# A change to a kernel

A Trainium2 kernel in raw Bass. Each change is traced through the code before it is run; then its result is given, and at the end why.

## The inputs

From the reference program:

~~~python
D_MODEL = 2048
BATCH = 1
SEQ = 256
DEPTH = 1
N_META = 16
BLOCK = 128
PAD = BLOCK - N_META
ATT_WIDTH = D_MODEL // 2
ATT_HEAD_DIM = 64
ATT_Q_HEADS = ATT_WIDTH // ATT_HEAD_DIM
ATT_KV_HEADS = 2
ATT_GROUP = ATT_Q_HEADS // ATT_KV_HEADS
ATT_KV_WIDTH = ATT_KV_HEADS * ATT_HEAD_DIM
WINDOW = 128
ROPE_THETA = 10000.0
RET_WIDTH = D_MODEL - ATT_WIDTH
RET_HEAD_DIM = 256
RET_HEADS = RET_WIDTH // RET_HEAD_DIM
MIX_WIDTH = ATT_WIDTH + RET_WIDTH
SPLITS = [ATT_WIDTH,
          ATT_WIDTH + ATT_KV_WIDTH,
          ATT_WIDTH + 2 * ATT_KV_WIDTH,
          ATT_WIDTH + 2 * ATT_KV_WIDTH + RET_WIDTH,
          ATT_WIDTH + 2 * ATT_KV_WIDTH + 2 * RET_WIDTH,
          ATT_WIDTH + 2 * ATT_KV_WIDTH + 3 * RET_WIDTH]
IN_COLS = ATT_WIDTH + 2 * ATT_KV_WIDTH + 4 * RET_WIDTH
PEER_HEADS = 8
PEER_N_KEYS = 128
PEER_N_EXPERTS = PEER_N_KEYS * PEER_N_KEYS
PEER_D_KEY = 256
PEER_HALF = PEER_D_KEY // 2
PEER_TOPK = 16
PEER_TOKEN_BLOCK = 128
LN_EPS = 1e-5
def setup_inputs(seed: int = 0) -> dict:
    key = jax.random.key(seed)
    ks = jax.random.split(key, 16)
    nrm = lambda k, shape: jax.random.normal(k, shape, jnp.float32)
    x = nrm(ks[0], (BATCH, SEQ, D_MODEL))
    meta_tokens = nrm(ks[1], (N_META, D_MODEL))
    ln_in_g = 1.0 + 0.02 * nrm(ks[2], (D_MODEL,))
    ln_in_b = 0.02 * nrm(ks[3], (D_MODEL,))
    beta = DEEPNORM_BETA
    col_scale = jnp.concatenate([
        jnp.ones((ATT_WIDTH + ATT_KV_WIDTH,), jnp.float32),
        jnp.full((ATT_KV_WIDTH,), beta, jnp.float32),
        jnp.ones((2 * RET_WIDTH,), jnp.float32),
        jnp.full((RET_WIDTH,), beta, jnp.float32),
        jnp.ones((RET_WIDTH,), jnp.float32)])
    w_in = nrm(ks[4], (DEPTH, D_MODEL, IN_COLS)) * (D_MODEL ** -0.5) * col_scale
    att_sinks = 0.5 * nrm(ks[5], (DEPTH, ATT_Q_HEADS))
    w_out = nrm(ks[6], (DEPTH, MIX_WIDTH, D_MODEL)) * (MIX_WIDTH ** -0.5) * beta
    ln_mix_g = 1.0 + 0.02 * nrm(ks[7], (DEPTH, D_MODEL))
    ln_mix_b = 0.02 * nrm(ks[8], (DEPTH, D_MODEL))
    peer_wq = nrm(ks[9], (DEPTH, D_MODEL, PEER_HEADS * PEER_D_KEY)) * (D_MODEL ** -0.5)
    peer_subkeys = nrm(ks[10], (DEPTH, PEER_HEADS, 2, PEER_N_KEYS, PEER_HALF)) * (PEER_HALF ** -0.5)
    peer_u = nrm(ks[11], (DEPTH, PEER_N_EXPERTS, D_MODEL)) * (D_MODEL ** -0.5)
    peer_v = nrm(ks[12], (DEPTH, PEER_N_EXPERTS, D_MODEL)) * beta
    ln_ffn_g = 1.0 + 0.02 * nrm(ks[13], (DEPTH, D_MODEL))
    ln_ffn_b = 0.02 * nrm(ks[14], (DEPTH, D_MODEL))
    return {"x": x, "meta_tokens": meta_tokens, "ln_in_g": ln_in_g, "ln_in_b": ln_in_b,
            "w_in": w_in, "att_sinks": att_sinks, "w_out": w_out,
            "ln_mix_g": ln_mix_g, "ln_mix_b": ln_mix_b,
            "peer_wq": peer_wq, "peer_subkeys": peer_subkeys, "peer_u": peer_u, "peer_v": peer_v,
            "ln_ffn_g": ln_ffn_g, "ln_ffn_b": ln_ffn_b}
def setup_inputs(seed=0):
    import zlib
    import numpy as np
    out = dict(_drawn_inputs(seed))
    spreads = {}
    factors = {'att_sinks': 8.0, 'ln_ffn_g': 2.779, 'ln_ffn_b': 2.788}
    for name, (base, spread) in spreads.items():
        noise = np.random.default_rng([zlib.crc32(name.encode()), seed]).standard_normal(out[name].shape)
        drawn = base * np.exp(spread * noise) if base else spread * noise
        out[name] = __import__('jax').numpy.asarray(drawn.astype(out[name].dtype))
    for name, factor in factors.items():
        out[name] = (out[name] * factor).astype(out[name].dtype)
    return out
~~~

## The kernel

This version passes the check below. Parts that the changes do not touch are left out, as marked.

~~~python
import math
from contextlib import ExitStack
import concourse.bass as bass
from concourse import mybir
F32 = mybir.dt.float32
F32R = mybir.dt.float32r
U32 = mybir.dt.uint32
ALU = mybir.AluOpType
ACT = mybir.ActivationFunctionType
AX = mybir.AxisListType
P = 128
D = 2048
KC = D // P
META = 16
TILES = 2
TOK = TILES * P
KEYS = META + TOK
GCOLS = 512
QK = 2
LOADS = KC // QK
LATE = 3 * LOADS // 4
NRAW, NSPLIT = 4, 6
STAGES = 3
AQ_HEADS, AHD = 16, 64
RET_HEADS, RHD = 4, 256
COL_AK = AQ_HEADS * AHD
COL_RET = COL_AK + 4 * AHD
LN_EPS = 1e-5
ALPHA = 2.0 ** 0.25
NEG = -1e30
NORM_TILES = (TILES, 1, TILES, TILES)
PH, TOPK, NKEY = 8, 16, 128
PICKS = PH * TOPK
PARTS = PH
SLOTS = (8, 4)
OCT = 8
TURNS = TOPK // OCT
GROUP = 4
PAIR = GROUP // 2
BANKS = 4
GRID_BANKS = 2
ROUNDS = P // (BANKS * GROUP)
FILLS = BANKS * 2
POOL_FILLS = (3, 7)
HOT_SLOTS = 3
V_RAW, V_SPLIT = 4, 2
C_ROPE_A = 0
C_ROPE_R = C_ROPE_A + 3 * 64
C_MASK = C_ROPE_R + 3 * 256
C_DECAY = C_MASK + 144 + 256
C_END = C_DECAY + RET_HEADS * 2 * TOK
def projection_groups():
    groups = [("aq", 0, 512, (0, 1)), ("aq", 512, 512, (0, 1)), ("akv", COL_AK, 256, (0, 1, 2))]
    width = RET_HEADS * RHD
    for pair in range(2):
        for n, kind in enumerate(("rq", "rk", "rv", "rg")):
            groups.append((kind, COL_RET + n * width + pair * 512, 512,
                           (0, 1) if kind in ("rq", "rg") else (0, 1, 2)))
    return groups
GROUPS = projection_groups()
def schedule():
    turn = lambda g: [("turn", g, b) for b in GROUPS[g][3]]
    rope = lambda g: [("rope", g, b) for b in GROUPS[g][3]]
    copy = lambda g: [("copy", g, b) for b in GROUPS[g][3]]
    att = [(g, t) for g in range(2) for t in range(TILES)]
    s = [("ln", "in"), ("proj", 0), ("ln", "meta")] + turn(0) + [("proj", 1)] + rope(0) + turn(1)
    s += [("proj", 2)] + rope(1) + turn(2) + copy(2) + [("proj", 3)] + rope(2) + turn(3)
    s += [("proj", 4)] + rope(3) + turn(4) + [("attS", *att[0])]
    s += [("proj", 5)] + copy(5) + rope(4) + [("attO", *att[0]), ("attS", *att[1])]
    s += [("proj", 6)] + copy(6) + [("retS", 0), ("attO", *att[1]), ("attS", *att[2]), ("retO", 0)]
    s += [("proj", 7)] + turn(7) + [("retS", 1), ("attO", *att[2]), ("retT", 0), ("attS", *att[3]), ("retO", 1)]
    s += [("proj", 8)] + rope(7) + turn(8) + [("attO", *att[3]), ("retT", 1)]
    s += [("proj", 9)] + rope(8) + copy(9) + [("retS", 2)]
    s += [("proj", 10)] + copy(10) + [("retO", 2)]
    s += [("out", 0, 0, 2), ("retS", 3), ("retT", 2), ("out", 0, 2, 4), ("retO", 3), ("out", 0, 4, LATE)]
    s += [("retT", 3), ("out", 0, LATE, LOADS)]
# ... lines 77 to 85 left out
SCHED = schedule()
class Plan:
    def __init__(self):
# ... lines 89 to 99 left out
        def tile(key, engines):
            self.unit[key] = len(self.readers)
            self.readers.append(tuple(engines))
        for job in SCHED:
# ... lines 104 to 130 left out
            if kind == "rope":
                self.stage[job] = self.stage[("turn", *job[1:])] = len(self.stage_t)
                self.stage_t.append(self.t[job][0])
        self.freed = []
# ... lines 135 to 140 left out
PLAN = Plan()
def build(nc, x, meta, ln_in_g, ln_in_b, w_in, sinks, w_out, ln_mix_g, ln_mix_b, wq, subkeys,
          peer_u, peer_v, ln_ffn_g, ln_ffn_b, consts, ident_c, iota_c, out):
    with ExitStack() as ctx:
        sem = lambda name: ctx.enter_context(nc.semaphore(name))
        def at(name, shape, offset, dt=F32):
            return nc.alloc_sbuf_tensor_at(name, [P] + shape, dt, offset=offset)
        small = lambda name, shape, dt=F32: ctx.enter_context(nc.sbuf_tensor(name, [P] + shape, dt))
        ident = small("ident", [P])
        iota = small("iota", [P])
        stats = small("stats", [TILES, 4, 6])
        mv = small("mv", [TILES, 2])
        rstd = small("rstd", [2, TILES])
        ids = small("ids", [TILES, PICKS], U32)
        gates = small("gates", [TILES, PICKS])
        sink = small("sink", [AQ_HEADS])
        mx = small("mx", [4, 8])
        gn = small("gn", [2, TILES])
        gsum = small("gsum", [2, PH])
        lot = [small(f"lot{i}", [3, BANKS * GROUP]) for i in range(2)]
        idq = small("idq", [2, OCT], U32)
        KB = 1024
        r_stream = -(-nc.sbuf_base // 32) * 32
        r_hT = r_stream + 4 * (4 * TOK + 4 * KEYS + 5 * GCOLS)
        r_work = r_hT + 4 * KC * KEYS
        r_qT = r_work + 8 * KB
        r_rest = r_qT + 8 * KB
        r_hT_lo = r_rest
        r_mix = r_hT_lo + 4 * KC * KEYS
        r_raw = r_mix + 32 * KB
        r_split = r_raw + NRAW * QK * 4 * GCOLS
        r_tab = r_split + NSPLIT * 2 * QK * 4 * GCOLS
# ... lines 173 to 180 left out
        mixT = at("mixT", [KC, TOK], r_mix, F32R)
        mixT_lo = at("mixT_lo", [KC, TOK], r_mix + 16 * KB, F32R)
        w_raw = at("w_raw", [NRAW, QK, GCOLS], r_raw)
        w_hi = at("w_hi", [NSPLIT, QK, GCOLS], r_split, F32R)
# ... lines 185 to 191 left out
        pqT = at("pqT", [2 * PH, TOK], r_mix)
        skT = at("skT", [2 * PH, NKEY], r_mix + 16 * KB)
        subn = at("subn", [4, P], r_mix + 24 * KB)
        work = at("work", [8 * TOK], r_work)
        prob = work[:, :].rearrange("p (h k) -> p h k", h=8)
        qT = at("qT", [8, TOK], r_qT)
        stage = at("stage", [STAGES, GCOLS], r_misc)
        pT = at("pT", [2, 4, P], r_misc + 6 * KB)
        kT = at("kT", [2, KEYS], r_misc + 10 * KB)
        av = at("av", [3, P], r_misc + 10 * KB + 8 * KEYS)
        sT = at("sT", [5 * P], r_misc + 10 * KB + 8 * KEYS + 12 * P)
        gated = at("gated", [TILES, RHD], r_misc + 10 * KB + 8 * KEYS + 32 * P)
        r_tail = r_rest + 4 * NKEY * TOK
        grid = at("grid", [NKEY, TOK], r_rest)
        U = [at(f"U{i}", [D], r) for i, r in enumerate((r_tail, r_tail + 8 * KB, r_hT, r_hT + 8 * KB)
                                                      + (r_rest, r_rest + 8 * KB, r_raw + 16 * KB, r_raw + 24 * KB))]
        hot = [[at(f"hot{e}{i}", [2, PAIR, P], r + 2 * KB * i) for i in range(n)]
               for e, n, r in ((0, 2, r_tail + 16 * KB), (1, HOT_SLOTS, r_tail + 8 * KB))]
        turned = at("turned", [3, P], r_tail + 20 * KB)
        square = at("square", [2, 256], r_tail + 22 * KB)
        alphaI = at("alphaI", [P], r_tail + 20 * KB + 12 * P)
        halves = at("halves", [TILES, 2, PICKS], r_stream + 16 * KB)
        dots = at("dots", [TILES * PICKS], r_hT + 16 * KB)
        v_raw = [at(f"v_raw{i}", [D], r) for i, r in enumerate((r_work, r_qT, r_tail, r_tail + 8 * KB))]
        v_hi = [at(f"v_hi{i}", [D], r, F32R) for i, r in enumerate((r_hT, r_stream))]
        v_lo = [at(f"v_lo{i}", [D], r + 8 * KB, F32R) for i, r in enumerate((r_hT, r_stream))]
        g_hi = at("g_hi", [V_SPLIT, TOK], r_tail + 16 * KB, F32R)
        g_lo = at("g_lo", [V_SPLIT, TOK], r_tail + 18 * KB, F32R)
        gb_last = at("gb_last", [2, D], r_rest)
        result = at("result", [TILES, D], r_rest + 16 * KB)
        h_saved = nc.dram_tensor("h_saved", (TOK, D), F32, kind="Internal").ap()
        def psum(name, dt=F32):
            return ctx.enter_context(nc.psum_tensor(name, [P, 512], dt))
# ... lines 225 to 231 left out
        hi_done = sem("hi_done")
        lo_done = {"pool": sem("lo_done_pool"), "dve": sem("lo_done_dve")}
        w_used = sem("w_used")
        saved, back = sem("saved"), sem("back")
        tables_in = sem("tables_in")
        pj_full = sem("pj_full")
        pj_read = {"dve": sem("pj_read_dve"), "act": sem("pj_read_act")}
        t_full, t_hi = sem("t_full"), sem("t_hi")
        t_read = {"dve": sem("t_read_dve"), "act": sem("t_read_act")}
        d_full, d_read = sem("d_full"), sem("d_read")
        stage_full = sem("stage_full")
        dve_step = sem("dve_step")
        act_step = sem("act_step")
        norm_var, norm_sd = sem("norm_var"), sem("norm_sd")
        ln_part, ln_done = sem("ln_part"), sem("ln_done")
        soft_max, soft_exp, soft_prob = sem("soft_max"), sem("soft_exp"), sem("soft_prob")
        ret_gated = sem("ret_gated")
        gate_ready, keys_taken = sem("gate_ready"), sem("keys_taken")
        gvar, gsd = sem("gvar"), sem("gsd")
        picks_ready = sem("picks_ready")
        fexp_in, fexp_out = sem("fexp_in"), sem("fexp_out")
        def rope_tab(kind, b, n):
            half = AHD // 2 if kind[0] == "a" else RHD // 2
            o = (C_ROPE_A if kind[0] == "a" else C_ROPE_R) + b * 2 * half
            return consts_sb[0:n, o:o + half], consts_sb[0:n, o + half:o + 2 * half]
# ... lines 257 to 264 left out
        loads += [(src, g * GCOLS, GCOLS, q) for src in (w_out, wq) for g in range(4) for q in range(LOADS)]
        first_out = len(GROUPS) * LOADS
        first_wq = first_out + 4 * LOADS
        last_unit = [PLAN.unit[("proj", g, GROUPS[g][3][-1])] for g in range(len(GROUPS))]
        last_unit += [PLAN.unit[(kind, g, b)] for kind, b in (("out", 1), ("pq", 3)) for g in range(4)]
        def wait_used(eng, n):
            group, q = divmod(n, LOADS)
            if q == LOADS - 1:
                eng.wait_ge(pj_full, last_unit[group] + 1)
            else:
                eng.wait_ge(w_used, group * (LOADS - 1) + q + 1)
        def lo_by(n):
            return "dve" if n >= first_out + 2 * LOADS - 2 else "pool"
        def wait_split(eng, n):
            eng.wait_ge(lo_done[lo_by(n)], sum(lo_by(m) == lo_by(n) for m in range(n + 1)))
        def split_rest(eng, n):
            cols = loads[n][2]
            eng.tensor_tensor(w_lo[:, n % NSPLIT, :, 0:cols], w_raw[:, n % NRAW, :, 0:cols],
                              w_hi[:, n % NSPLIT, :, 0:cols].bitcast(F32), ALU.subtract).then_inc(lo_done[lo_by(n)], 1)
        def wait_t_read(eng, t):
            last, count = PLAN.t_read[t]
            eng.wait_ge(t_read[last], count)
        sub_in_q = [sem(f"sub_in{i}") for i in range(4)]
        u_in = [sem(f"u_in{i}") for i in range(SLOTS[0])]
        u_free = sem("u_free")
        ids_staged = sem("ids_staged")
        slot_seen = sem("slot_seen")
        lot_taken = [sem(f"lot_taken{i}") for i in range(2)]
        gelus, weights, weights_t, turned_ready = sem("gelus"), sem("weights"), sem("weights_t"), sem("turned_ready")
        hot_full, hot_used = [sem(f"hot_full{i}") for i in range(2)], sem("hot_used")
        grid_read = sem("grid_read")
        alpha_ready, seeded = sem("alpha_ready"), sem("seeded")
        v_in = [sem(f"v_in{i}") for i in range(V_RAW)]
        g_rounded = sem("g_rounded")
        v_added = sem("v_added")
        v_rounded, v_split, v_used = sem("v_rounded"), sem("v_split"), sem("v_used")
        out_done = sem("out_done")
        acc = [tb + db, pj]
        by_key = lambda n: qT[:, n, :].rearrange("p (m k) -> p m k", m=16)
        sv, si, sif = by_key(0), by_key(1).bitcast(U32), by_key(2)
        fv = qT[:, 3, 0:PICKS].rearrange("p (m k) -> p m k", m=8)
        fi = qT[:, 3, PICKS:].bitcast(U32).rearrange("p (m k) -> p m k", m=8)
        by_half = lambda n: qT[:, n, :].rearrange("p (s m k) -> p s m k", s=2, m=8)
# ... lines 308 to 310 left out
        def _(sp):
# ... lines 312 to 316 left out
            sp.dma_start(xm, meta).then_inc(x_in[2], 16)
            sp.dma_start(iota[:, :], iota_c).then_inc(consts_in, 16)
            sp.dma_start(sink[:, :], sinks.partition_broadcast(P)).then_inc(consts_in, 16)
            for n, (src, c0, cols, q) in enumerate(loads):
                if n >= NRAW:
                    wait_split(sp, n - NRAW)
# ... lines 323 to 346 left out
            def load_chunk(c, k):
                sp.dma_start(v_raw[k][:, :], peer_v[bass.ts(c, P), :]).then_inc(v_in[k], 16)
            for k in range(V_RAW):
                if k == 0:
# ... lines 351 to 353 left out
                if k == 3:
                    sp.wait_ge(hot_used, 2 + TILES * ROUNDS * FILLS)
                load_chunk(k, k)
            for first, end in ((1, 16), (16, NKEY // V_RAW)):
# ... lines 358 to 372 left out
        def _(pe):
            def unit_bank(u):
                if u >= 4:
                    for e, n in PLAN.freed[u - 4].items():
                        pe.wait_ge(pj_read[e], n)
                return pj[u % 4]
            def t_bank(t):
                if t >= 2:
                    wait_t_read(pe, t - 2)
                return tb[t % 2]
            def d_bank(d):
                if d >= 2:
                    pe.wait_ge(d_read, d - 1)
                return db[d % 2]
            def product(units, group, q0, q1, lhs, rows_of, cols, ready=None):
                for q in range(q0, q1):
                    n = group * LOADS + q
# ... lines 390 to 406 left out
            for job in SCHED:
# ... lines 408 to 467 left out
                    def pv(pair):
                        wait_t_read(pe, PLAN.t[job][pair])
                        for e in range(2):
                            o = out_bank[64 * e:64 * e + 64, pair * P:(pair + 1) * P]
                            nc.tensor.matmul(o, av[0:n0, 2 if tile == 0 else 0, 64 * g:64 * g + 64],
                                             pT[0:n0, pair % 2, 2 * e, :], start=True, stop=False)
                            last = nc.tensor.matmul(o, av[:, tile, 64 * g:64 * g + 64],
                                                    pT[:, pair % 2, 2 * e + 1, :], start=False, stop=True)
                        return last
# ... lines 477 to 510 left out
                elif kind == "retO":
# ... lines 512 to 520 left out
                    nc.tensor.matmul(bank[:, RHD:2 * RHD], sT[:, 2 * P:3 * P], v(1), start=False,
                                     stop=True).then_inc(d_full, 1)
                elif kind == "retT":
                    hd = job[1]
# ... lines 525 to 578 left out
            for e in ("act", "dve"):
                pe.wait_ge(t_read[e], max(n for last, n in PLAN.t_read if last == e))
            pe.wait_ge(d_read, sum(map(len, PLAN.d.values())))
            pe.wait_ge(pj_read["act"], PLAN.freed[-1]["act"])
            def seed(tile, c):
                return nc.tensor.matmul(acc[tile][c][:, :], alphaI[:, :], h[:, tile, c * 512:(c + 1) * 512],
                                        start=True, stop=False, skip_group_check=True)
            for tile in range(TILES):
                if tile == 1:
# ... lines 588 to 590 left out
                bank = acc[0][1]
                for s_, src in enumerate((halves[:, tile, 0, :], halves[:, tile, 1, :],
                                          dots[:, tile * PICKS:(tile + 1) * PICKS])):
                    last = nc.tensor.transpose(bank[:, s_ * P:(s_ + 1) * P], src, ident[:, :])
                last.then_inc(weights_t, 1)
                if tile == 1:
                    for c in range(GRID_BANKS, 4):
                        seed(1, c)
                    pe.wait_ge(turned_ready, TILES)
                    seed(0, 1)
                with pe.Fori(0, ROUNDS) as i:
                    r = i + tile * ROUNDS
                    for b in range(BANKS):
                        pe.wait_ge(grid_read, r * BANKS + b + 1)
                        bank = pj[b % GRID_BANKS]
                        for f in range(2):
                            g = 2 * b + f
                            if tile == 0:
                                pe.wait_ge(hot_full[0], i * FILLS + g + 1)
                                src = hot[0][f]
                            elif g in POOL_FILLS:
                                m = POOL_FILLS.index(g)
                                pe.wait_ge(hot_full[0], i * len(POOL_FILLS) + (ROUNDS * FILLS + m + 1))
                                src = hot[0][m]
                            else:
                                m = sum(x not in POOL_FILLS for x in range(g))
                                pe.wait_ge(hot_full[1], i * (FILLS - len(POOL_FILLS)) + m + 1)
                                src = hot[1][m % HOT_SLOTS]
                            for j in range(PAIR):
                                o = (PAIR * f + j) * P
                                last = nc.tensor.matmul(bank[:, o:o + P], src[:, 1, j, :], src[:, 0, j, :],
                                                        start=True, stop=True)
                            last.then_inc(hot_used, 1)
            pe.wait_ge(grid_read, GRID_BANKS + TILES * ROUNDS * BANKS)
            for c in range(GRID_BANKS):
                last = seed(1, c)
            last.then_inc(seeded, 1)
            def chunk(c, k):
                pe.wait_ge(v_split, c + 1)
                for tile in range(TILES):
                    cols = slice(tile * P, (tile + 1) * P)
                    for n in range(4):
                        d = slice(n * 512, (n + 1) * 512)
                        for g, v in ((g_hi, v_hi), (g_hi, v_lo), (g_lo, v_hi)):
                            last = nc.tensor.matmul(acc[tile][n][:, :], g[:, k, cols], v[k][:, d],
                                                    start=False, stop=False, skip_group_check=True)
                    last.then_inc(v_added if tile == 0 else v_used, 1)
            with pe.Fori(0, NKEY // V_SPLIT) as i:
# ... lines 639 to 641 left out
        def _(act):
            steps = [0]
            def link(ins):
                steps[0] += 1
                ins.then_inc(act_step, 1)
                act.wait_ge(act_step, steps[0])
            def norm_sqrt(n):
                act.wait_ge(norm_var, n + 1)
                sd = rstd[:, 0, 0:NORM_TILES[n]]
                nc.scalar.activation(sd, sd, ACT.Sqrt).then_inc(norm_sd, 1)
            def gate_exp(tile):
                act.wait_ge(fexp_in, (tile + 1) * PARTS)
                nc.scalar.activation(gates[:, tile, :], gates[:, tile, :], ACT.Exp).then_inc(fexp_out, 1)
            rounded = [0]
            def round_weights(until):
                for n in range(rounded[0], min(until, len(loads))):
                    act.wait_ge(raw_in[n % NRAW], 16 * (n // NRAW + 1))
                    if n >= NSPLIT:
                        wait_used(act, n - NSPLIT)
                    cols = loads[n][2]
                    nc.scalar.copy(w_hi[:, n % NSPLIT, :, 0:cols], w_raw[:, n % NRAW, :, 0:cols]).then_inc(hi_done, 1)
                    rounded[0] = n + 1
            for job in SCHED:
# ... lines 665 to 689 left out
                elif kind == "rope":
# ... lines 691 to 702 left out
                    dst = {"aq": lambda: qT[:, 4 * g:4 * g + 4, b * P:(b + 1) * P],
                           "akv": lambda: kT[:, :, k0:k1],
                           "rq": lambda: rqT[:, :, b * P:(b + 1) * P],
                           "rk": lambda: rkT[:, :, k0:k1]}[gk]()
                    nc.scalar.copy(dst, src).then_inc(t_read["act"], 1)
                elif kind == "copy":
                    _, g, b = job
# ... lines 710 to 716 left out
                    if GROUPS[g][0] == "akv":
                        act.wait_ge(pj_read["dve"], PLAN.freed[u]["dve"])
                        nc.scalar.copy(av[0:n, b, :], pj[u % 4][0:n, P:2 * P]).then_inc(pj_read["act"], 1)
                    elif GROUPS[g][0] == "rv":
                        nc.scalar.copy(rv[0:n, b, :], pj[u % 4][0:n, :]).then_inc(pj_read["act"], 1)
                    else:
                        nc.scalar.activation(rg[:, b, :], pj[u % 4][:, :], ACT.Silu).then_inc(pj_read["act"], 1)
# ... lines 724 to 731 left out
                elif kind == "attO":
                    _, g, tile = job
                    n0 = META if tile == 0 else P
                    for pair, t in enumerate(PLAN.t[job]):
# ... lines 736 to 738 left out
                        if tile == 0:
                            nc.scalar.copy(dst[0:META, :, 0, :], src[0:META, :, 0, :])
                            nc.scalar.copy(dst[:, :, 1, :], src[:, :, 1, :]).then_inc(t_read["act"], 1)
                        else:
                            nc.scalar.copy(dst, src).then_inc(t_read["act"], 1)
                elif kind == "retO":
                    act.wait_ge(gvar, job[1] + 1)
                    nc.scalar.activation(gn[:, 1, :], gn[:, 1, :], ACT.Sqrt).then_inc(gsd, 1)
                elif kind == "retT":
# ... lines 748 to 750 left out
                    c0 = 8 + 2 * hd
                    nc.scalar.copy(mixT[:, c0:c0 + 2, :].rearrange("p c (t n) -> p t c n", t=2),
                                   tb[t % 2][:, :].rearrange("p (t c n) -> p t c n", t=2, c=2)).then_inc(t_hi, 1)
                elif kind == "subT":
                    t = PLAN.t[job][0]
                    act.wait_ge(t_full, t + 1)
                    nc.scalar.copy(skT[:, 4 * job[1]:4 * job[1] + 4, :],
                                   tb[t % 2][:, :].rearrange("p (c n) -> p c n", c=4)).then_inc(t_read["act"], 1)
                elif kind == "pq":
                    for b in range(4):
                        u = PLAN.unit[("pq", job[1], b)]
                        act.wait_ge(pj_full, u + 1)
                        nc.scalar.copy(pqT[:, 4 * job[1] + b, :], pj[u % 4][:, 0:TOK]).then_inc(pj_read["act"], 1)
                elif kind == "ps":
                    _, tile, b = job
                    if (tile, b) == (1, 0):
                        act.wait_ge(keys_taken, PARTS)
                    u = PLAN.unit[job]
                    act.wait_ge(pj_full, u + 1)
                    nc.scalar.copy(work[:, b * 512:(b + 1) * 512], pj[u % 4][:, :]).then_inc(pj_read["act"], 1)
            def turn_over(tile):
                act.wait_ge(u_free, SLOTS[0] + (tile + 1) * PICKS)
                d = dots[:, tile * PICKS:(tile + 1) * PICKS]
                nc.scalar.activation(d, d, ACT.Gelu).then_inc(gelus, 1)
                act.wait_ge(weights_t, tile + 1)
                nc.scalar.copy(turned[:, :, :], acc[0][1][:, 0:3 * P].rearrange("p (s t) -> p s t", s=3)
                               ).then_inc(turned_ready, 1)
            def copy_grids(r, tile, first):
                for b in range(BANKS):
                    act.wait_ge(hot_used, 2 + r * FILLS + 2 * b + 2)
                    nc.scalar.copy(grid[:, :, bass.ds(first + b * GROUP, GROUP)].rearrange("p a t -> p t a"),
                                   pj[b % GRID_BANKS][:, :].rearrange("p (t a) -> p t a", t=GROUP)).then_inc(grid_read, 1)
            gate_exp(0)
            turn_over(0)
            for r in range(ROUNDS):
                if r == ROUNDS - 2:
                    gate_exp(1)
                copy_grids(r, 0, r * BANKS * GROUP)
            def round_rows(k, loaded, used=None):
                act.wait_ge(v_in[k], loaded * 16)
                if used is not None:
                    act.wait_ge(v_used, used)
                nc.scalar.copy(v_hi[k % V_SPLIT][:, :], v_raw[k][:, :]).then_inc(v_rounded, 1)
            def round_grid(c, k):
                nc.scalar.copy(g_hi[:, k % V_SPLIT, :], grid[:, bass.ds(c, 1), :].rearrange("p a t -> p (a t)")
                               ).then_inc(g_rounded, 1)
            turn_over(1)
            round_rows(0, 1)
            with act.Fori(0, ROUNDS) as i:
                copy_grids(i + ROUNDS, 1, i * (BANKS * GROUP) + P)
            act.wait_ge(grid_read, GRID_BANKS + TILES * ROUNDS * BANKS)
            round_grid(0, 0)
            for k in range(1, V_RAW):
                if k == 1:
                    act.wait_ge(seeded, 1)
                round_rows(k, 1, k - 1 if k >= V_SPLIT else None)
                round_grid(k, k)
            with act.Fori(1, NKEY // V_RAW) as i:
                for k in range(V_RAW):
                    round_rows(k, i + 1, i * V_RAW + (k - 1))
                    round_grid(i * V_RAW + k, k)
            norm_sqrt(3)
        dve_steps = [0]
        def link(ins):
            dve_steps[0] += 1
            ins.then_inc(dve_step, 1)
            nc.vector.wait_ge(dve_step, dve_steps[0])
        def take_lot(eng, lot_, taken, r, i):
            eng.tensor_copy(lot_[:, :, :], turned[:, :, bass.ts(i, BANKS * GROUP)]).then_inc(taken, 1)
            eng.wait_ge(taken, r + 1)
        def fill_hot(eng, lot_, rows_, f, tokens, done):
            for j in tokens:
                one = lambda s: lot_[:, s, f * PAIR + j:f * PAIR + j + 1]
                eng.tensor_scalar(rows_[:, 0, j, :], iota[:, :], one(0), None, ALU.is_equal)
                last = eng.tensor_scalar(rows_[:, 1, j, :], iota[:, :], one(1), one(2), ALU.is_equal, ALU.mult)
            if tokens[-1] == PAIR - 1:
                last.then_inc(done, 1)
        def norm_rows(number, n=P):
            tiles = slice(0, NORM_TILES[number])
            for tile in range(NORM_TILES[number]):
                last = nc.vector.bn_aggr(mv[0:n, tile, :], stats[0:n, tile, :, :].rearrange("p a b -> p (a b)"))
            link(last)
            if n < P:
                link(nc.vector.memset(rstd[:, 0, tiles], 1.0))
            nc.vector.tensor_scalar_add(rstd[0:n, 0, tiles], mv[0:n, tiles, 1], LN_EPS).then_inc(norm_var, 1)
            nc.vector.wait_ge(norm_sd, number + 1)
            link(nc.vector.reciprocal(rstd[0:n, 1, tiles], rstd[0:n, 0, tiles]))
        def norm_columns(parts, gain_bias, done):
            for dst, src, n, tile, cols in parts:
                last = nc.vector.scalar_tensor_tensor(out=dst, in0=src, scalar=mv[0:n, tile, 0:1],
                                                      in1=gain_bias[0:n, 0, cols], op0=ALU.subtract, op1=ALU.mult)
            link(last)
            for dst, src, n, tile, cols in parts:
                nc.vector.scalar_tensor_tensor(out=dst, in0=dst, scalar=rstd[0:n, 1, tile:tile + 1],
                                               in1=gain_bias[0:n, 1, cols], op0=ALU.mult, op1=ALU.add).then_inc(done, 1)
        @block.vector
        def _(dve):
            def best_keys(tile, part):
# ... lines 849 to 852 left out
                def step(f):
                    for s, m in enumerate(ms):
                        last = f(s, m)
                    link(last)
                step(lambda s, m: nc.vector.max(sv[:, m, 0:8], s3[:, m, :]))
                step(lambda s, m: nc.vector.max_index(si[:, m, 0:8], sv[:, m, 0:8], s3[:, m, :]))
                step(lambda s, m: nc.vector.match_replace(rest[s], sv[:, m, 0:8], s3[:, m, :], -3e38))
                step(lambda s, m: nc.vector.max(sv[:, m, 8:16], rest[s]))
                step(lambda s, m: nc.vector.max_index(si[:, m, 8:16], sv[:, m, 8:16], rest[s]))
                both = slice(2 * part, 2 * part + 2)
                nc.vector.tensor_copy(sif[:, both, :], si[:, both, :]).then_inc(keys_taken, 1)
            def picks(tile, part):
                dve.wait_ge(keys_taken, tile * PARTS + part + 1)
# ... lines 866 to 893 left out
            def norm_gates(tile):
                dve.wait_ge(fexp_out, tile + 1)
                gv = by_pick(gates[:, tile, :])
                link(nc.vector.reduce_sum(gsum[:, 0, :], gv, AX.X))
                link(nc.vector.reciprocal(gsum[:, 1, :], gsum[:, 0, :]))
                link(nc.vector.tensor_tensor(gv, gv, gsum[:, 1, :].unsqueeze(2).to_broadcast([P, PH, TOPK]), ALU.mult))
            def rope(src, dst, heads, half, cos, sin, n, twice):
                r = lambda a: a[0:n, 0:heads * 2 * half].rearrange("p (a s c) -> p a s c", a=heads, s=2)
                bc = lambda tab: tab.unsqueeze(1).unsqueeze(1).to_broadcast([n, heads, 2, half])
                a, b = r(ropeA), r(ropeB)
                s4 = src.rearrange("p (a s c) -> p a s c", a=heads, s=2)
                nc.vector.tensor_tensor(a, s4, bc(cos), ALU.mult)
                ins = nc.vector.tensor_tensor(b, s4, bc(sin), ALU.mult)
                ins.then_inc(pj_read["dve"], 1)
                return a, b
            def ln_rest(t, part, src):
                dve.wait_ge(t_hi, PLAN.t_split[t] + 1)
                nc.vector.tensor_tensor(hT_lo[part], src, hT[part].bitcast(F32), ALU.subtract).then_inc(t_read["dve"], 1)
            split = [0]
            def split_weights(until):
                for n in range(split[0], min(until, len(loads))):
                    if lo_by(n) == "dve":
                        dve.wait_ge(hi_done, n + 1)
                        split_rest(nc.vector, n)
                    split[0] = n + 1
            for job in SCHED:
# ... lines 920 to 940 left out
                    def rests(q):
                        for tile in range(TILES):
                            t = PLAN.t[job][TILES * q + tile]
                            part = (slice(None), slice(4 * q, 4 * q + 4), slice(*spots[tile]))
                            ln_rest(t, part, tb[t % 2][:, :].rearrange("p (k n) -> p k n", k=4))
# ... lines 946 to 995 left out
                elif kind == "attS":
# ... lines 997 to 1001 left out
                    if n:
                        before = ("attO", (n - 1) // 2, (n - 1) % 2)
                        dve.wait_ge(t_full, PLAN.t[before][3] + 1)
                    for i, d in enumerate(PLAN.d[job]):
                        dve.wait_ge(d_full, d + 1)
# ... lines 1007 to 1087 left out
            for j in range(TILES * PARTS):
                tile = j // PARTS
                after = divmod(j + 2, PARTS) if j + 2 < TILES * PARTS else None
                for turn in range(TURNS):
                    for n in range((j * TURNS + turn) * OCT, (j * TURNS + turn + 1) * OCT):
                        slot = n % SLOTS[tile]
                        row = U[slot][:, :]
                        before = tile * (PICKS // SLOTS[0])
                        dve.wait_ge(u_in[slot], (before + (n - tile * PICKS) // SLOTS[tile] + 1) * 16)
                        nc.vector.tensor_tensor_reduce(out=row, in0=row, in1=h[:, tile, :], scale=1.0,
                                                       scalar=0.0, op0=ALU.mult, op1=ALU.add,
# ... lines 1099 to 1102 left out
                    norm_gates(tile)
                if j % PARTS == PARTS - 1:
                    dve.wait_ge(gelus, tile + 1)
                    d = dots[:, tile * PICKS:(tile + 1) * PICKS]
                    nc.vector.tensor_tensor(d, d, gates[:, tile, :], ALU.mult).then_inc(weights, 1)
                if after:
                    picks(*after)
            dve.wait_ge(turned_ready, 2)
            mine = [f for f in range(FILLS) if f not in POOL_FILLS]
            with dve.Fori(0, ROUNDS) as i:
                take_lot(nc.vector, lot[1], lot_taken[1], i, i)
                for m, f in enumerate(mine):
                    before = mine[m - HOT_SLOTS] if m >= HOT_SLOTS else mine[m - HOT_SLOTS + len(mine)] - FILLS
                    dve.wait_ge(hot_used, i * FILLS + (2 + ROUNDS * FILLS + before + 1))
                    fill_hot(nc.vector, lot[1], hot[1][m % HOT_SLOTS], f, range(PAIR), hot_full[1])
                dve.wait_ge(hot_full[1], (i + 1) * len(mine))
            def split_chunk(c, k):
                dve.wait_ge(v_rounded, c + 1)
                nc.vector.tensor_tensor(v_lo[k % V_SPLIT][:, :], v_raw[k][:, :], v_hi[k % V_SPLIT][:, :].bitcast(F32),
                                        ALU.subtract)
                dve.wait_ge(g_rounded, c + 1)
                nc.vector.tensor_tensor(g_lo[:, k % V_SPLIT, :], grid[:, bass.ds(c, 1), :].rearrange("p a t -> p (a t)"),
                                        g_hi[:, k % V_SPLIT, :].bitcast(F32), ALU.subtract).then_inc(v_split, 1)
            with dve.Fori(0, NKEY // V_RAW) as i:
                for k in range(V_RAW):
# ... lines 1128 to 1135 left out
            for tile in range(TILES):
                for half in range(2):
                    groups = [(c, slice(512 * c, 512 * c + 512)) for c in (2 * half, 2 * half + 1)]
                    norm_columns([(result[:, tile, cols], acc[tile][c][:, :], P, tile, cols) for c, cols in groups],
                                 gb_last, ln_part)
        @block.gpsimd
        def _(pool):
            for n in range(len(loads)):
                if lo_by(n) == "pool":
                    pool.wait_ge(hi_done, n + 1)
                    split_rest(nc.gpsimd, n)
            nc.gpsimd.engine_nop().then_inc(u_free, SLOTS[0])
            nc.gpsimd.engine_nop().then_inc(hot_used, 2)
            nc.gpsimd.engine_nop().then_inc(grid_read, GRID_BANKS)
            ids_flat = ids[:, :, :].rearrange("p t n -> p (t n)")
            def gather(n, turn, k, slots):
                pool.wait_ge(u_free, n * OCT + (k + 1 + SLOTS[0] - slots))
                nc.gpsimd.sem_inc(slot_seen, 1)
                nc.gpsimd.indirect_dma_start(
                    out=U[k % slots][:, :], out_offset=None, in_=peer_u,
                    in_offset=bass.IndirectOffsetOnAxis(ap=idq[:, turn, k:k + 1], axis=0)
                ).then_inc(u_in[k % slots], 16)
            for tile in range(TILES):
                with pool.Fori(0, PARTS) as i:
                    part = i + tile * PARTS
                    pool.wait_ge(picks_ready, part + 1)
                    for turn in range(TURNS):
                        n = part * TURNS + turn
                        nc.gpsimd.tensor_copy(idq[:, turn, :], ids_flat[:, bass.ts(n, OCT)]).then_inc(ids_staged, 1)
                        pool.wait_ge(ids_staged, n + 1)
                        for k in range(OCT):
# ... lines 1167 to 1169 left out
                            if tile == 1:
                                if turn == 0 and k == 0:
                                    pool.wait_ge(turned_ready, 1)
                                    take_lot(nc.gpsimd, lot[0], lot_taken[0], i, i)
                                f = turn * (OCT // PAIR) + k // PAIR
                                if k % PAIR == 0:
                                    pool.wait_ge(hot_used, i * FILLS + f + 1)
                                    nc.gpsimd.sem_inc(slot_seen, 1)
                                fill_hot(nc.gpsimd, lot[0], hot[0][f % 2], f, (k % PAIR,), hot_full[0])
                    if tile == 1:
                        pool.wait_ge(hot_full[0], (i + 1) * FILLS)
                        nc.gpsimd.sem_inc(slot_seen, 1)
            pool.wait_ge(turned_ready, 2)
            with pool.Fori(0, ROUNDS) as i:
                take_lot(nc.gpsimd, lot[0], lot_taken[0], i + ROUNDS, i)
                for m, f in enumerate(POOL_FILLS):
                    pool.wait_ge(hot_used, i * FILLS + (2 + ROUNDS * FILLS - FILLS + f + 1))
                    nc.gpsimd.sem_inc(slot_seen, 1)
                    fill_hot(nc.gpsimd, lot[0], hot[0][m], f, range(PAIR), hot_full[0])
                pool.wait_ge(hot_full[0], i * len(POOL_FILLS) + (ROUNDS * FILLS + len(POOL_FILLS)))
                nc.gpsimd.sem_inc(slot_seen, 1)
def constants():
    import numpy as np
    f = np.float32
    c = np.zeros((P, C_END), f)
    for b, first in ((0, META), (1, META + P), (2, 0)):
        pos = (first + np.arange(P)).astype(f)
        for dh, o in ((AHD, C_ROPE_A), (RHD, C_ROPE_R)):
            inv = f(10000.0) ** (-np.arange(0, dh, 2, dtype=f) / f(dh))
            ang = (pos[:, None] * inv[None, :]).astype(f)
            w = dh // 2
            c[:, o + b * dh:o + b * dh + w] = np.cos(ang.astype(np.float64))
            c[:, o + b * dh + w:o + (b + 1) * dh] = np.sin(ang.astype(np.float64))
    i = np.arange(P)[:, None]
    for o, lo, keys, tile in ((C_MASK, 0, META + P, 0), (C_MASK + META + P, META, TOK, 1)):
        diff = (META + tile * P + i) - (lo + np.arange(keys)[None, :])
        c[:, o:o + keys] = np.where((diff >= 0) & (diff < 128), 0.0, NEG)
    q = np.arange(TOK)[None, :]
    for hd in range(RET_HEADS):
        g = 1.0 - 2.0 ** (-5.0 - hd)
        own = np.where(q - i >= 0, g ** np.maximum(q - i, 0).astype(np.float64), 0.0)
        met = g ** (q + META - i).astype(np.float64)
        o = C_DECAY + hd * 2 * TOK
        c[:, o:o + TOK] = own * RHD ** -0.5
        c[:, o + TOK:o + 2 * TOK] = met * RHD ** -0.5
    return c, np.eye(P, dtype=f), np.tile(np.arange(P, dtype=f), (P, 1))
def kernel(x, meta_tokens, ln_in_g, ln_in_b, w_in, att_sinks, w_out, ln_mix_g, ln_mix_b,
# ... lines 1217 to 1221 left out
    consts, ident, iota = constants()
# ... lines 1223 to 1233 left out
    for name, value in given.items():
        arrays["in_" + name] = a = np.ascontiguousarray(value)
        args.append(nc.dram_tensor("in_" + name, a.shape, mybir.dt.from_np(a.dtype), kind="ExternalInput").ap())
    out = nc.dram_tensor("layer_out", (TOK, D), F32, kind="ExternalOutput").ap()
# ... lines 1238 to 1241 left out
~~~

## The check

Each version is built for the chip and then run in the instruction-level simulator with its race detector on. The run must end, and the outputs must be finite and agree with the reference within bounds. A version can fail by a data race, a semaphore race, a deadlock, NaN or inf, wrong values, a read of memory that it has not written, or a refusal by the build. The simulator fills memory that was never written with NaN and refuses most reads of bytes that still belong to an earlier tile.

## Change 1, to the kernel above

~~~diff
--- before.py
+++ after.py
@@ -41,7 +41,7 @@
 GRID_BANKS = 2
 ROUNDS = P // (BANKS * GROUP)
 FILLS = BANKS * 2
-POOL_FILLS = (3, 7)
+POOL_FILLS = (1, 4, 7)
 HOT_SLOTS = 3
 V_RAW, V_SPLIT = 4, 2
 C_ROPE_A = 0
@@ -157,6 +157,7 @@
         mx = small("mx", [4, 8])
         gn = small("gn", [2, TILES])
         gsum = small("gsum", [2, PH])
+        lot_a = small("lot_a", [BANKS * GROUP])
         lot = [small(f"lot{i}", [3, BANKS * GROUP]) for i in range(2)]
         idq = small("idq", [2, OCT], U32)
         KB = 1024
@@ -205,8 +206,9 @@
         grid = at("grid", [NKEY, TOK], r_rest)
         U = [at(f"U{i}", [D], r) for i, r in enumerate((r_tail, r_tail + 8 * KB, r_hT, r_hT + 8 * KB)
                                                       + (r_rest, r_rest + 8 * KB, r_raw + 16 * KB, r_raw + 24 * KB))]
-        hot = [[at(f"hot{e}{i}", [2, PAIR, P], r + 2 * KB * i) for i in range(n)]
-               for e, n, r in ((0, 2, r_tail + 16 * KB), (1, HOT_SLOTS, r_tail + 8 * KB))]
+        hot = [[at(f"hot{e}{i}", [2, PAIR, P], r) for i, r in enumerate(places)]
+               for e, places in enumerate(((r_tail + 16 * KB, r_tail + 18 * KB, r_tail + 14 * KB),
+                                           [r_tail + 8 * KB + 2 * KB * i for i in range(HOT_SLOTS)]))]
         turned = at("turned", [3, P], r_tail + 20 * KB)
         square = at("square", [2, 256], r_tail + 22 * KB)
         alphaI = at("alphaI", [P], r_tail + 20 * KB + 12 * P)
@@ -241,7 +243,7 @@
         d_full, d_read = sem("d_full"), sem("d_read")
         stage_full = sem("stage_full")
         dve_step = sem("dve_step")
-        act_step = sem("act_step")
+        act_step, a_step = sem("act_step"), sem("a_step")
         norm_var, norm_sd = sem("norm_var"), sem("norm_sd")
         ln_part, ln_done = sem("ln_part"), sem("ln_done")
         soft_max, soft_exp, soft_prob = sem("soft_max"), sem("soft_exp"), sem("soft_prob")
@@ -292,6 +294,7 @@
         lot_taken = [sem(f"lot_taken{i}") for i in range(2)]
         gelus, weights, weights_t, turned_ready = sem("gelus"), sem("weights"), sem("weights_t"), sem("turned_ready")
         hot_full, hot_used = [sem(f"hot_full{i}") for i in range(2)], sem("hot_used")
+        hot_a = sem("hot_a")
         grid_read = sem("grid_read")
         alpha_ready, seeded = sem("alpha_ready"), sem("seeded")
         v_in = [sem(f"v_in{i}") for i in range(V_RAW)]
@@ -611,6 +614,7 @@
                             elif g in POOL_FILLS:
                                 m = POOL_FILLS.index(g)
                                 pe.wait_ge(hot_full[0], i * len(POOL_FILLS) + (ROUNDS * FILLS + m + 1))
+                                pe.wait_ge(hot_a, i * len(POOL_FILLS) + m + 1)
                                 src = hot[0][m]
                             else:
                                 m = sum(x not in POOL_FILLS for x in range(g))
@@ -775,17 +779,25 @@
                 act.wait_ge(weights_t, tile + 1)
                 nc.scalar.copy(turned[:, :, :], acc[0][1][:, 0:3 * P].rearrange("p (s t) -> p s t", s=3)
                                ).then_inc(turned_ready, 1)
-            def copy_grids(r, tile, first):
-                for b in range(BANKS):
+            def copy_grids(r, first, banks):
+                for b in banks:
                     act.wait_ge(hot_used, 2 + r * FILLS + 2 * b + 2)
                     nc.scalar.copy(grid[:, :, bass.ds(first + b * GROUP, GROUP)].rearrange("p a t -> p t a"),
                                    pj[b % GRID_BANKS][:, :].rearrange("p (t a) -> p t a", t=GROUP)).then_inc(grid_read, 1)
+            def fill_a(i, m):
+                rows_a, f = hot[0][m][:, 0, :, :], POOL_FILLS[m]
+                for j in range(PAIR):
+                    t = f * PAIR + j
+                    last = nc.scalar.activation(rows_a[:, j, :], iota[:, :], ACT.Abs, bias=lot_a[:, t:t + 1], scale=-1.0)
+                last.then_inc(a_step, 1)
+                act.wait_ge(a_step, i * (len(POOL_FILLS) + 1) + m + 2)
+                nc.scalar.activation(rows_a, rows_a, ACT.Relu, bias=1.0, scale=-1.0).then_inc(hot_a, 1)
             gate_exp(0)
             turn_over(0)
             for r in range(ROUNDS):
                 if r == ROUNDS - 2:
                     gate_exp(1)
-                copy_grids(r, 0, r * BANKS * GROUP)
+                copy_grids(r, r * BANKS * GROUP, range(BANKS))
             def round_rows(k, loaded, used=None):
                 act.wait_ge(v_in[k], loaded * 16)
                 if used is not None:
@@ -796,8 +808,16 @@
                                ).then_inc(g_rounded, 1)
             turn_over(1)
             round_rows(0, 1)
+            act.wait_ge(turned_ready, TILES)
             with act.Fori(0, ROUNDS) as i:
-                copy_grids(i + ROUNDS, 1, i * (BANKS * GROUP) + P)
+                nc.scalar.copy(lot_a[:, :], turned[:, 0, bass.ts(i, BANKS * GROUP)]).then_inc(a_step, 1)
+                act.wait_ge(a_step, i * (len(POOL_FILLS) + 1) + 1)
+                place = i * (BANKS * GROUP) + P
+                fill_a(i, 0)
+                fill_a(i, 1)
+                copy_grids(i + ROUNDS, place, (0,))
+                fill_a(i, 2)
+                copy_grids(i + ROUNDS, place, range(1, BANKS))
             act.wait_ge(grid_read, GRID_BANKS + TILES * ROUNDS * BANKS)
             round_grid(0, 0)
             for k in range(1, V_RAW):
@@ -818,10 +838,11 @@
         def take_lot(eng, lot_, taken, r, i):
             eng.tensor_copy(lot_[:, :, :], turned[:, :, bass.ts(i, BANKS * GROUP)]).then_inc(taken, 1)
             eng.wait_ge(taken, r + 1)
-        def fill_hot(eng, lot_, rows_, f, tokens, done):
+        def fill_hot(eng, lot_, rows_, f, tokens, done, both=True):
             for j in tokens:
                 one = lambda s: lot_[:, s, f * PAIR + j:f * PAIR + j + 1]
-                eng.tensor_scalar(rows_[:, 0, j, :], iota[:, :], one(0), None, ALU.is_equal)
+                if both:
+                    eng.tensor_scalar(rows_[:, 0, j, :], iota[:, :], one(0), None, ALU.is_equal)
                 last = eng.tensor_scalar(rows_[:, 1, j, :], iota[:, :], one(1), one(2), ALU.is_equal, ALU.mult)
             if tokens[-1] == PAIR - 1:
                 last.then_inc(done, 1)
@@ -1185,7 +1206,7 @@
                 for m, f in enumerate(POOL_FILLS):
                     pool.wait_ge(hot_used, i * FILLS + (2 + ROUNDS * FILLS - FILLS + f + 1))
                     nc.gpsimd.sem_inc(slot_seen, 1)
-                    fill_hot(nc.gpsimd, lot[0], hot[0][m], f, range(PAIR), hot_full[0])
+                    fill_hot(nc.gpsimd, lot[0], hot[0][m], f, range(PAIR), hot_full[0], both=False)
                 pool.wait_ge(hot_full[0], i * len(POOL_FILLS) + (ROUNDS * FILLS + len(POOL_FILLS)))
                 nc.gpsimd.sem_inc(slot_seen, 1)
 def constants():
~~~

### Trace

1. Hunks, in order.
- `POOL_FILLS = (1, 4, 7)`: three fills of eight per round instead of two. It drives PE's `m`, Pool's last loop and DVE's `mine`.
- `lot_a`: 16 floats per partition, 64 bytes.
- `hot`: explicit places. `hot[0]` gains a third buffer at `r_tail + 14 KB`; `hot[1]` stays at +8, +10 and +12 KB.
- `a_step` and `hot_a`: new semaphores.
- PE: one more wait, on `hot_a`, for Pool's fills of tile 1.
- ACT: `copy_grids` takes a list of banks; `fill_a` writes half 0 of `hot[0][m]`; the tile 1 loop copies `lot_a`, and mixes fills with copies.
- `fill_hot`: a `both` flag. Pool's last loop passes `both=False`.

2. Places. A hot buffer is 2·2·128·4 = 2048 bytes, so `hot[0][2]` covers `r_tail` +14 to +16 KB, after `hot[1][2]` at +12 to +14. `U1` (+8 to +16 KB) and `v_raw[3]` (same bytes) overlap it.
`U1` is last read by the dot products of tile 1. `turn_over(1)` waits `u_free` for all picks before `turned_ready` reaches 2, and ACT and Pool both wait for 2.
`v_raw[3]` loads only after `sp.wait_ge(hot_used, 2 + TILES * ROUNDS * FILLS)`, when every hot buffer has been used. `g_hi` and `g_lo` land on the other two after the full `grid_read` wait. The place is free.

3. `lot_a` and `a_step`. Per round there is one increment for the copy and three in `fill_a`, so 4 = `len(POOL_FILLS) + 1`. Round 0 waits 1, then 2, 3, 4; round 3 waits 13, then 14, 15, 16; round 7 waits 29, then 30, 31, 32. Only ACT increments it, and each wait follows its own increment. The increment sits on the second Abs; the PSUM page of the Trainium skill calls ScalarE's queue strict FIFO, and the first Abs precedes it.
Next round's copy over `lot_a` follows those waits. `turned` is read after `act.wait_ge(turned_ready, TILES)`. The bytes and the counts agree.

4. Values of `fill_a`. Abs(a − k) is 0 at the match and at least 1 elsewhere, for the integer indices that `ALU.is_equal` compared before. Relu(1 − that) gives 1 or 0. The bias `[128,1]` pointer and the float forms fit ACTIVATE, and operands are in SBUF. Pool still writes half 1 (`rows_[:, 1, j, :]`), and ACT half 0 (`hot[0][m][:, 0, :, :]`), so their bytes are disjoint. Tile 0's Pool fills keep `both=True`, and PE there asks only for `hot_full[0]`.
`iota` reaches ACT after Pool has already used it in fills that PE consumed and ACT awaited through `hot_used`.

5. Does ACT overwrite half 0 while PE still reads it? `fill_a` has no wait on `hot_used`. The preceding ACT work is `copy_grids` of the previous round, whose last wait (b = 3) is 2 + r·8 + 8, meaning all eight fills were used. For i = 0 the tile 0 copies waited 2 + 56 + 8 = 66. That orders every `fill_a` after PE's earlier reads.

6. Does the mixed ACT order deadlock? `copy_grids` b = 0 waits for fills 0 and 1; fill 1 needs `hot_a` 3i + 1, which `fill_a(i, 0)` gave. Fill 4 is given before that copy too. Fill 7 is given by `fill_a(i, 2)` before b = 1 to 3. PE's `grid_read` waits start with two credits. No circular wait arises here.

7. Pool's reuse. For m, f it waits `i * FILLS + (58 + f + 1)`: round 1, f = 1 waits 68 = 2 + 64 + 1 + 1, the use of fill 1 in round 0 of tile 1. Each `hot[0][m]` serves one fill number per round, so that is its previous reader. In round 0 the buffers' tile 0 readers precede the second `weights_t`, hence `turned_ready` 2. `hot_full[0]` is 64 plus 3 per round on both sides (PE round 7, m = 2: 21 + 64 + 3 = 88; Pool produces 64 + 24 = 88).

8. DVE's reuse, which has no edited line but depends on `POOL_FILLS`. Now `mine = [0, 2, 3, 5, 6]`, five long; before it was six long, `[0, 1, 2, 4, 5, 6]`. The slot is `hot[1][m % HOT_SLOTS]`, with three slots:
- m = 0: fill 0, slot 0
- m = 1: fill 2, slot 1
- m = 2: fill 3, slot 2
- m = 3: fill 5, slot 0
- m = 4: fill 6, slot 1

PE computes the same `m % HOT_SLOTS`, and its `hot_full[1]` stride is 8 − 3 = 5, so the pairing of data with slot is right. The question is whether the wait names the slot's last reader.
The line is `mine[m - HOT_SLOTS] if m >= HOT_SLOTS else mine[m - HOT_SLOTS + len(mine)] - FILLS`. It steps back three fills in a continuous sequence, while the slot restarts at 0 each round. With six fills, a multiple of three, both agree; with five they do not.

9. Round 0 by hand: m = 0, 1, 2 wait 62, 64, 65; already 66. m = 3 waits for fill 0 (67) and m = 4 for fill 2 (69), both correct.
Round 1, m = 0: `before` = `mine[2]` − 8 = −5, so the wait is 8 + 62 = 70, which is fill 3 of round 0 used (2 + 64 + 4). But slot 0's latest contents are fill 5 of round 0, whose use makes `hot_used` 72. m = 1: `before` = `mine[3]` − 8 = −3, wait 72, fill 5 used; slot 1 holds fill 6, whose use makes 73. m = 2 waits 73, though slot 2 needs only 70.
Round 7, m = 0 waits 56 + 62 = 118, while its slot's reader, fill 5 of round 6, brings 120.

10. Does anything else order DVE's round 1 write behind PE's read of fill 5? `take_lot` waits only on DVE's own `lot_taken[1]`; the end of the round waits on DVE's own `hot_full[1]`. Neither involves PE. After fill 3 is used, PE must still pass fill 4, which waits on Pool and ACT, and `grid_read` for bank b = 2, while DVE may already have finished fills 5 and 6. At 70, DVE writes `hot[1][0]` while PE's fill 5 matmuls may be pending or reading the same bytes. Nothing orders the pair.

11. Weighing. The allocation, ACT's new fills, Pool's counts and the wait order hold. The fault is DVE's reuse wait: from round 1 of tile 1, slots 0 and 1 can be rewritten one or two fills before PE has consumed them. The missing order exists on every schedule. Wrong grid values could follow where DVE really gets ahead, but the unordered write and read come first. The forecast is a data race between DVE's `fill_hot` on `hot[1][0]` and PE's matmul of fill 5.

Verdict before the run: it fails with a data race (chance of passing: 4 in 100).

### Result

The version failed with a data race.

~~~text
RaceCondition: Single-core race (core 0)
WRITE(hot10_88) without proper synchronization with prior op READ(hot10_88) which is PE instruction #3009, but this WRITE is only synchronized with PE instructions through #3006.
Prior Instruction I-3980 :  PE Matmult wait:S[hot_full1]>=R[PE_tmp_3977] out=[dt.float32@pj0_set+256:[[512, 128], [1, 128]]] in=[dt.float32@hot10_88_set:[[512, 128], [1, 128]], dt.float32@hot10_88_set+256:[[512, 128], [1, 128]]] start_tensor_calc=True stop_tensor_calc=True tile_size=(128, 128) tile_position=(0, 0) 
Current Instruction I-6880 : DVE TensorScalarPtr wait:S[hot_used]>=R[DVE_tmp_6877] out=[dt.float32@hot10_88_set:[[512, 128], [1, 128]]] in=[dt.float32@iota_set:[[128, 128], [1, 128]], dt.float32@lot1_set:[[48, 128], [1, 1]]] op0=AluOpType.is_equal reverse0=False op1=AluOpType.bypass reverse1=False apply_transpose=False is_tensor_scalar_addr=False is_scalar_tensor_tensor=False is_tensor_tensor_scan=False negate_second_output=False 
~~~

## Trying a fix

Step 9 of the trace found this fault. The message's DVE write to `hot10` is round 1's m = 0 fill. Its wait at 70 covers PE through #3006, the end of fill 3, while PE #3009 (`pj0_set+256`) is fill 5. The repair must name each slot's last fill.

~~~diff
--- before.py
+++ after.py
@@ -1134,5 +1134,5 @@
                 take_lot(nc.vector, lot[1], lot_taken[1], i, i)
                 for m, f in enumerate(mine):
-                    before = mine[m - HOT_SLOTS] if m >= HOT_SLOTS else mine[m - HOT_SLOTS + len(mine)] - FILLS
+                    before = mine[m - HOT_SLOTS] if m >= HOT_SLOTS else mine[m::HOT_SLOTS][-1] - FILLS
                     dve.wait_ge(hot_used, i * FILLS + (2 + ROUNDS * FILLS + before + 1))
                     fill_hot(nc.vector, lot[1], hot[1][m % HOT_SLOTS], f, range(PAIR), hot_full[1])
~~~

`mine[m::HOT_SLOTS][-1]` gives fills 5, 6 and 3 for slots 0, 1 and 2, so round 1 waits for 72, 73 and 70. Within a round the old term is already right. No wait names a fill that needs the data it holds back, so no deadlock should arise. No space or semaphore count changes. The remaining risk is a second fault in ACT's new fills or `hot_a`, which the first stop may have hidden. Chance of passing: 87 in 100.

The patched version passed the check.

The pass bears out that waiting for each slot's last fill removes the race, and that no other fault of the change stops this check; it was not run on a chip. It cures the fault. Round 1's waits go from 70, 72 and 73 to 72, 73 and 70, so slots 0 and 1 wait for their true readers, and slot 2 drops an excess. Every part of the change stays, and the printed code shows no other place to mend.

## Why change 1 failed

The rule, from the code and the message, is that a rewrite must wait for its slot's latest reader. Before the change the line was safe because `mine` had six entries, a multiple of `HOT_SLOTS`, so three fills back across the round boundary was always the same slot. A chip could be harmed: the Trainium skill's page "Trainium Architecture — The Big Picture" calls unsynced concurrent access to the same memory a real hazard.

The trace in hindsight. The forecast was right. Step 8 decided it by setting `m % HOT_SLOTS` beside the wait's step of three, and steps 9 and 10 carried it to the exact pair in the message. The patched version settles, for the simulator, the closings of steps 2 to 7 on the third buffer, `lot_a`, `a_step`, ACT's order and Pool's counts, since it keeps those lines. Whether PE's data was really overwritten early is not shown by any run.

To carry over. When a change alters how many fills per round share a ring of slots whose index restarts each round, recompute the slot's last reader across the round boundary. A wait that steps back by the ring size is right there only if the count is a multiple of that size.
